# A change to a kernel

A Trainium2 kernel in Tile for eight cores. Each change is traced through the code before it is run; then its result is given, and at the end why.

## The inputs

From the reference program:

~~~python
D_MODEL = 1024
BATCH = 1
SEQ = 1024
DEPTH = 2
CHUNK = 64
LEFT_CHUNKS = 8
BAND = LEFT_CHUNKS + 1
ATTN_HEAD_DIM = 64
ATTN_HEADS = D_MODEL // ATTN_HEAD_DIM
MAX_REL = 256
DN_HEAD_DIM = 128
DN_HEADS = D_MODEL // DN_HEAD_DIM
DN_WIDTH = DN_HEADS * DN_HEAD_DIM
CONV_K = 4
D_FF = 4 * D_MODEL
EPS = 1e-6
N_MIXERS = 2
N_ATTN_LAYERS = (DEPTH + 1) // 2
N_DN_LAYERS = DEPTH // 2
kernel_name = "hybrid_chunk_attn_gated_deltanet_encoder"
_drawn_inputs = setup_float32
def setup_float32(seed: int = 0) -> dict:
    key = jax.random.key(0)
    ks = jax.random.split(key, 18)
    f32 = jnp.float32
    def nrm(k, shape, fan_in, gain=1.0):
        return jax.random.normal(k, shape, f32) * (gain * fan_in ** -0.5)
    def gains(k, shape):
        return 1.0 + 0.02 * jax.random.normal(k, shape, f32)
    NA, NB = N_ATTN_LAYERS, N_DN_LAYERS
    x = jax.random.normal(ks[0], (BATCH, SEQ, D_MODEL), f32)
    attn_norm = gains(ks[1], (NA, D_MODEL))
    attn_w_qkv = nrm(ks[2], (NA, D_MODEL, 3 * D_MODEL), D_MODEL)
    attn_rel_bias = 0.1 * jax.random.normal(ks[3], (NA, ATTN_HEADS, 2 * MAX_REL + 1), f32)
    attn_w_o = nrm(ks[4], (NA, D_MODEL, D_MODEL), D_MODEL)
    dn_norm = gains(ks[5], (NB, D_MODEL))
    dn_w_in = nrm(ks[6], (NB, D_MODEL, 4 * DN_WIDTH + 2 * DN_HEADS), D_MODEL)
    dn_conv_w = nrm(ks[7], (NB, CONV_K, 3 * DN_WIDTH), CONV_K)
    dn_a_log = jnp.log(jax.random.uniform(ks[8], (NB, DN_HEADS), f32, 1.0, 16.0))
    dt = jnp.exp(jax.random.uniform(ks[9], (NB, DN_HEADS), f32,
                                    math.log(1e-3), math.log(1e-1)))
    dn_dt_bias = dt + jnp.log(-jnp.expm1(-dt))
    dn_head_norm = gains(ks[10], (NB, DN_HEAD_DIM))
    dn_w_o = nrm(ks[11], (NB, DN_WIDTH, D_MODEL), DN_WIDTH)
    mlp_norm = gains(ks[12], (DEPTH, D_MODEL))
    mlp_w_up = nrm(ks[13], (DEPTH, D_MODEL, D_FF), D_MODEL)
    mlp_w_down = nrm(ks[14], (DEPTH, D_FF, D_MODEL), D_FF, gain=0.5)
    final_norm = gains(ks[15], (D_MODEL,))
    return {"x": x, "attn_norm": attn_norm, "attn_w_qkv": attn_w_qkv,
            "attn_rel_bias": attn_rel_bias, "attn_w_o": attn_w_o,
            "dn_norm": dn_norm, "dn_w_in": dn_w_in, "dn_conv_w": dn_conv_w,
            "dn_a_log": dn_a_log, "dn_dt_bias": dn_dt_bias, "dn_head_norm": dn_head_norm,
            "dn_w_o": dn_w_o, "mlp_norm": mlp_norm, "mlp_w_up": mlp_w_up,
            "mlp_w_down": mlp_w_down, "final_norm": final_norm}
def setup_float32(seed=0):
    import zlib
    import numpy as np
    out = dict(_drawn_inputs(seed))
    spreads = {}
    factors = {'attn_norm': 8.0,
     'attn_rel_bias': 5.131,
     'dn_norm': 3.475,
     'dn_head_norm': 16.223,
     'mlp_norm': 3.303,
     'final_norm': 8.173}
    for name, (base, spread) in spreads.items():
        noise = np.random.default_rng([zlib.crc32(name.encode()), seed]).standard_normal(out[name].shape)
        drawn = base * np.exp(spread * noise) if base else spread * noise
        out[name] = __import__('jax').numpy.asarray(drawn.astype(out[name].dtype))
    for name, factor in factors.items():
        out[name] = (out[name] * factor).astype(out[name].dtype)
    return out
def setup_inputs():
    return {k: jnp.asarray(v).astype(jnp.bfloat16) for k, v in setup_float32(0).items()}
~~~

## The kernel

This version passes the check below. Parts that the changes do not touch are left out, as marked.

~~~python
import random
import concourse.bass as bass
import concourse.tile as tile
from concourse import mybir
_N = 8
_AX = ("core_a", "core_b", "hbm")
BF = mybir.dt.bfloat16
F16 = mybir.dt.float16
F32 = mybir.dt.float32
AF = mybir.ActivationFunctionType
ALU = mybir.AluOpType
X = mybir.AxisListType.X
NEG = -1.0e30
EPS = 1e-6
def input_shard_spec():
    return {
        "attn_rel_bias": (None, _AX, None),
        "dn_a_log": (None, _AX),
        "dn_dt_bias": (None, _AX),
    }
def kernel(tc, ins, outs):
    nc = tc.nc
    out = outs[0]
    pid = nc.sync.partition_id()
    P = 128
    GROUPS = [list(range(_N))]
    x_in = ins["x"][0]
    wqkv_in = ins["attn_w_qkv"][0]
    win_in = ins["dn_w_in"][0]
    RING = 10
    cpool = tc.alloc_tile_pool(name="const", bufs=1)
    wpool = tc.alloc_tile_pool(name="wring", bufs=RING)
    def ctile(shape, dt, name, bufs=1, tag=None):
        return cpool.tile(shape, dt, name=name, tag=tag or name, bufs=bufs)
    nc.scalar.preload_act_table_set("natural_log_exp_and_others")
    last_dma = [None]
    def wload(kind, layer, c):
        t = wpool.tile([P, 4096], BF, name="wchunk", tag="wchunk")
        if kind == "din":
            src = win_in[:, c * 512:(c + 1) * 512].rearrange("(b p) n -> p b n", p=P)
            v = t[:].rearrange("p (b n) -> p b n", b=8)
        elif kind == "up":
            src = ins["mlp_w_up"][layer][:, c * 512:(c + 1) * 512].rearrange("(b p) n -> p b n", p=P)
            v = t[:].rearrange("p (b n) -> p b n", b=8)
        elif kind == "down":
            src = ins["mlp_w_down"][layer][c * 512:(c + 1) * 512, :].rearrange("(f p) n -> p f n", p=P)
            v = t[:].rearrange("p (f n) -> p f n", f=4)
        elif kind == "wo":
            src = ins["attn_w_o"][0][c * 512:(c + 1) * 512, :].rearrange("(f p) n -> p f n", p=P)
            v = t[:].rearrange("p (f n) -> p f n", f=4)
        else:
            src = ins["dn_w_o"][0][c * 512:(c + 1) * 512, :].rearrange("(f p) n -> p f n", p=P)
            v = t[:].rearrange("p (f n) -> p f n", f=4)
        last_dma[0] = nc.sync.dma_start(out=v, in_=src)
        return v
# ... lines 56 to 71 left out
    ap_ = tc.alloc_tile_pool(name="attn", bufs=1)
    def atile(shape, dt, name, bufs=1):
        return ap_.tile(shape, dt, name=name, tag=name, bufs=bufs)
    pa = tc.alloc_tile_pool(name="psA", bufs=1, space=bass.MemoryType.PSUM)
    def pstile(shape, dt, tag, bufs):
        return pa.tile(shape, dt, name=tag, tag=tag, bufs=bufs)
    def warm(ps, rhs, n):
        for _ in range(n):
            nc.tensor.matmul(ps, lhsT=warmB[:, 0:P], rhs=rhs, start=True, stop=True)
    x_sb = [None] * 8
    wq_raw = atile([P, 3, 8, P], BF, "wq_raw")
    def load_x(t):
        x_sb[t] = ap_.tile([P, 1024], BF, name="x%d" % t, tag="x", bufs=4)
        nc.sync.dma_start(out=x_sb[t][:], in_=x_in[t * P:(t + 1) * P, :])
    def load_wq(w):
        nc.sync.dma_start(out=wq_raw[:, w, :, :],
                          in_=wqkv_in[:, bass.ds(pid * P + w * 1024, P)].rearrange("(b p) n -> p b n", p=P))
# ... lines 89 to 94 left out
    def load_bias():
        for h in range(2):
            src = relsb[0:1, h, 129:130]
            src = bass.AP(tensor=src.tensor, offset=src.offset, ap=[list(src.ap[0]), [1, P], [1, 640]])
            nc.sync.dma_start(out=Fb[:, h, :], in_=src)
        nc.gpsimd.memset(Fb[0:64, :, 0:64], NEG)
        nc.gpsimd.memset(Fb[64:128, :, 576:640], NEG)
# ... lines 102 to 116 left out
    for w in range(3):
        nc.sync.dma_start(out=rows[25 + 4 * w:29 + 4 * w, :], in_=cw_in[:, bass.ds(pid * P + w * 1024, P)])
    x_own = ctile([P, 1024], BF, "x_own", tag="snd3")
    nc.sync.dma_start(out=x_own[:], in_=x_in[bass.ds(pid * P, P), :])
    wab = ctile([P, 8, 16], BF, "wab")
    ab2 = ctile([P, 2], BF, "ab2")
    wf = ctile([P, 1024], BF, "wf")
    wo_t = [wload("wo", 0, c) for c in range(2)]
    with nc.allow_non_contiguous_dma(reason="narrow columns"):
        nc.sync.dma_start(out=wab[:], in_=win_in[:, 4096:4112].rearrange("(b p) n -> p b n", p=P))
    nc.sync.dma_start(out=ab2[:, 0:1], in_=ins["dn_a_log"][0:1, :].partition_broadcast(P))
    nc.sync.dma_start(out=ab2[:, 1:2], in_=ins["dn_dt_bias"][0:1, :].partition_broadcast(P))
    up_t = {0: [wload("up", 0, c) for c in range(RING - 2)]}
    nc.sync.dma_start(out=wf[:], in_=ins["final_norm"][:].partition_broadcast(P))
    vecA = ctile([P, 8], F32, "vecA")
    vecs = ctile([P, 48], F32, "vecs")
    wq = atile([P, 3, 8, P], F16, "wq")
    hT = [atile([P, 8, 512], BF, "hT%d" % i) for i in range(2)]
    qpad = [[atile([P, 512], F16, "qp%d%d" % (h, i)) for i in range(2)] for h in range(2)]
    kT = atile([P, 1024], F16, "kT")
    V = atile([P, 8, P], F16, "V")
# ... lines 138 to 142 left out
    rs8 = atile([P, 8], F32, "rs8")
    sa = _Sched({"m": 4, "s": 2, "Sn": 4, "Pm": 5, "PT": 4, "ot": 3, "junk": 1, "D": 1})
    op = sa.op
    MM = 0.513e-3
    at = {}
    def a_square(t):
        junk = atile([P, 1024], BF, "junk", 1)
        nc.scalar.activation(out=junk[:], in_=x_sb[t][:], func=AF.Square, accum_out=ssq[:, t:t + 1])
    def a_flip(t):
        at["x", t] = pstile([P, 8, P], BF, "m", 4)
        for b in range(8):
            nc.tensor.transpose(at["x", t][:, b, :], x_sb[t][:, b * P:(b + 1) * P], identB[:])
    def a_vec():
        at["v"] = pstile([P, 1024], BF, "m", 4)
        nc.tensor.transpose(at["v"][:, 0:8], rowsA[:], identB[0:8, 0:8])
    def a_fold(w):
        (nc.gpsimd if w == 2 else nc.vector).tensor_tensor(
            out=wq[:, w, :, :], in0=wq_raw[:, w, :, :], in1=vecA[:].unsqueeze(2).to_broadcast([P, 8, P]), op=ALU.mult)
    def a_warm(n):
        if n == 0:
            at["warm"] = pstile([P, 512], F32, "m", 4)
        for _ in range(2):
            nc.tensor.matmul(at["warm"][:], lhsT=warmB[:, 0:P], rhs=warmB[:], start=True, stop=True)
    XR = [3.9, 4.8, 7.7, 8.5, 10.9, 11.7, 12.5, 13.3]
    WR = {1: 6.95, 0: 10.0, 2: 15.2}
# ... lines 168 to 171 left out
    op("DVE", 0.11, lambda: nc.vector.tensor_copy(vecA[:], at["v"][:, 0:8]), ["vp"], ["vecA"], [("m", "vp")])
# ... lines 173 to 177 left out
        op("DVE", 0.6, lambda t=t: nc.vector.tensor_copy(hT[t // 4][:, :, (t % 4) * P:(t % 4 + 1) * P], at["x", t][:]),
           [("xf", t)], [("hT", t)], [("m", "xf", t)])
    def a_D(i):
        at["D", i] = atile([P, 4, P], F32, "D", 1)
        (nc.gpsimd if i else nc.vector).tensor_tensor(
            out=at["D", i][:], in0=identF[:].unsqueeze(1).to_broadcast([P, 4, P]),
            in1=rs8[:, 4 * i:4 * i + 4].unsqueeze(2).to_broadcast([P, 4, P]), op=ALU.mult)
    def a_rbm(i):
        at["rbp", i] = pstile([P, 512], F32, "m", 4)
        nc.tensor.matmul(at["rbp", i][:], lhsT=onesF[:], rhs=at["D", i][:].rearrange("p a b -> p (a b)"), start=True,
                         stop=True)
    def a_rbc(i):
        at["rb", i] = atile([P, 512], F32, "rb%d" % i)
        nc.scalar.copy(at["rb", i][:], at["rbp", i][:])
    def a_proj(i, w, hh):
        if hh == 0:
            at["pj", i, w] = pstile([P, 512], F32, "m", 4)
        for b in range(4 * hh, 4 * hh + 4):
            nc.tensor.matmul(at["pj", i, w][:], lhsT=wq[:, w, b, :], rhs=hT[i][:, b, :], start=(b == 0), stop=(b == 7))
    def a_q(i, h):
        sl = slice(64 * h, 64 * h + 64)
        nc.vector.scalar_tensor_tensor(out=qpad[h][i][sl, :], in0=at["pj", i, 0][sl, :], scalar=0.125,
                                       in1=at["rb", i][sl, :], op0=ALU.mult, op1=ALU.mult)
    def a_v(t):
        i, t4 = t // 4, t % 4
        if t4 % 2 == 0:
            at["vp", t // 2] = pstile([P, 2, P], F32, "m", 4)
        for b in range(8):
            nc.tensor.matmul(at["vp", t // 2][:, t % 2, :], lhsT=hT[i][:, b, t4 * P:(t4 + 1) * P], rhs=wq[:, 2, b, :],
                             start=(b == 0), stop=(b == 7))
# ... lines 208 to 221 left out
        op("DVE", 0.6, lambda i=i: nc.vector.tensor_tensor(out=kT[:, i * 512:(i + 1) * 512], in0=at["pj", i, 1][:],
                                                           in1=at["rb", i][:], op=ALU.mult),
           [("pj", i, 1, 1), ("rb", i)], [("kT", i)], [("m", "pj", i, 1)])
# ... lines 225 to 231 left out
    def a_score(t, h):
        kb0 = max(0, t - 4)
        n = t - kb0 + 1
        if t < 4:
            if h == 0:
                at["S2", t] = pstile([P, 1024], F32, "s", 2)
            S = at["S", t, h] = at["S2", t][:, 512 * h:512 * h + 512]
        else:
            S = at["S", t, h] = pstile([P, 1024], F32, "s", 2)
# ... lines 241 to 244 left out
    def a_bias(t, h, n):
        at["Sn", t, h] = atile([P, 640], F32, "Sn", 4)
        at["nm", t, h] = atile([P, 1], F32, "nm", 8)
        nc.vector.tensor_tensor_reduce(out=at["Sn", t, h][:, 0:n * P], in0=at["S", t, h][:, 0:n * P],
                                       in1=Fb[:, h, n * P - 1::-1], scale=-1.0, scalar=3.0e38, op0=ALU.add, op1=ALU.min,
                                       accum_out=at["nm", t, h][:])
    def a_exp(t, h, n):
        at["Pm", t, h] = atile([P, 640], F16, "Pm", 5)
        at["rsum", t, h] = atile([P, 1], F32, "rsum", 8)
        nc.scalar.activation(out=at["Pm", t, h][:, 0:n * P], in_=at["Sn", t, h][:, 0:n * P], func=AF.Exp,
                             bias=at["nm", t, h][:], scale=-1.0, accum_out=at["rsum", t, h][:])
    def a_rec(t, h):
        at["rr", t, h] = atile([P, 1], F32, "rr", 8)
        nc.vector.reciprocal(at["rr", t, h][:], at["rsum", t, h][:])
    def a_pflip(t, h, n):
        at["tp", t, h] = pstile([P, 8, P], F16, "m", 4)
        for i in range(n):
            nc.tensor.transpose(at["tp", t, h][:, i, :], at["Pm", t, h][:, i * P:(i + 1) * P], identH[:])
    def a_pcopy(t, h, n):
        at["PT", t, h] = atile([P, 5, P], F16, "PT", 4)
        nc.vector.tensor_copy(at["PT", t, h][:, 0:n, :], at["tp", t, h][:, 0:n, :])
    def a_val(t, h, n):
        kb0 = max(0, t - 4)
        if h == 0:
            at["o", t] = pstile([P, 2, 64], F32, "m", 4)
        for i in range(n):
            nc.tensor.matmul(at["o", t][:, h, :], lhsT=at["PT", t, h][:, i, :], rhs=V[:, kb0 + i, h * 64:h * 64 + 64],
                             start=(i == 0), stop=(i == n - 1))
    def a_norm(t, h):
        if ("ok", t) not in at:
            at["ok", t] = atile([P, P], BF, "o_tok", 3)
        nc.scalar.mul(at["ok", t][:, h * 64:h * 64 + 64], at["o", t][:, h, :], at["rr", t, h][:])
    def a_oflip(t):
        at["of", t] = pstile([P, P], BF, "m", 4)
        nc.tensor.transpose(at["of", t][:], at["ok", t][:], identB[:])
    for t in range(8):
        n = t - max(0, t - 4) + 1
        for h in range(2):
            u = (t, h)
            SB = ("s", t) if t < 4 else ("s",) + u
# ... lines 285 to 300 left out
        op("DVE", 0.13, lambda t=t: nc.vector.tensor_copy(o_all[:, t * P:(t + 1) * P], at["of", t][:]), [("of", t)],
           [("oa", t)], [("m", "w", "of", t)])
    ENG = mybir.EngineType
    with tc.manual_schedule(engines={ENG.PE, ENG.Activation, ENG.DVE, ENG.Pool}):
        sa.run(3000); print("ATEND", sa.end)
    def vec_rest():
        vps = pstile([P, 1024], BF, "m", 4)
        nc.tensor.transpose(vps[:, 0:37], rows[0:37, :], identB[0:37, 0:37])
        nc.vector.tensor_copy(vecs[:, 0:37], vps[:, 0:37])
# ... lines 310 to 318 left out
    for w in range(3):
        for j in range(4):
            nc.gpsimd.tensor_scalar(out=cdiag[:, w, j, :], in0=identF[:], scalar1=vecs[:, 25 + 4 * w + j:26 + 4 * w + j],
                                    scalar2=1.0, op0=ALU.mult, op1=ALU.mult)
    pa.release()
    ap_.release()
    def a2a(dst, src):
        with tc.collective(replica_groups=GROUPS, shared_outs=[dst], sems=1) as cc:
            (recv,) = cc.sems
            cc.remote_dma_broadcast_einops(dst, src, remote_sem=recv, rearrange="R p (S t) -> S p R t")
            return cc.wait_inc(recv, 16, acquire=[dst])
    oT = ctile([P, 8, P], BF, "oT", tag="snd0")
    a2a(oT[:], o_all[:])
    pb = tc.alloc_tile_pool(name="psB", bufs=8, space=bass.MemoryType.PSUM, reuse_waits="tile")
    def bank(shape=None, dt=F32):
        return pb.tile(shape or [P, 512], dt, name="bk", tag="bk", bufs=8)
    wps = bank()
    warm(wps[:], o_all[:, 512:1024], 8)
    def out_proj(wt, oT_, resT, vm, nm_):
        xnT = ctile([P, 8, P], F32, nm_ + "T")
# ... lines 339 to 352 left out
        return xnT, xwT, sq
    def mlp_up(layer, xwT, r2=None):
        aT = ctile([P, 32, P], BF, "aT")
        for c in range(8):
            if c >= len(up_t[layer]):
                up_t[layer].append(wload("up", layer, c))
            wt = up_t[layer][c]
            ps = bank([P, 4, P])
            for f in range(4):
                for b in range(8):
                    nc.tensor.matmul(ps[:, f, :], lhsT=wt[:, b, f * P:(f + 1) * P], rhs=xwT[:, b, :],
                                     start=(b == 0), stop=(b == 7))
            r = ctile([P, 4, P], BF, "relu", 3)
            nc.scalar.activation(out=r[:], in_=ps[:], func=AF.Relu)
            r_ = r
            if r2 is not None:
                r_ = ctile([P, 4, P], BF, "relu2", 2)
                nc.gpsimd.tensor_tensor(out=r_[:], in0=r[:], in1=r2[:].unsqueeze(1).to_broadcast([P, 4, P]),
                                        op=ALU.mult)
            nc.vector.tensor_tensor(out=aT[:, c * 4:(c + 1) * 4, :], in0=r[:], in1=r_[:], op=ALU.mult)
        return aT
# ... lines 374 to 376 left out
        nc.tensor.matmul(ssp[:], lhsT=onesB[:], rhs=sq1[:, b, :], start=(b == 0), stop=(b == 7))
    r2 = ctile([P, P], F32, "r2")
    nc.vector.tensor_scalar(out=r2[:], in0=ssp[:], scalar1=1.0 / 1024, scalar2=EPS, op0=ALU.mult, op1=ALU.add)
    nc.vector.reciprocal(r2[:], r2[:])
    aT = mlp_up(0, x1w, r2)
    yb = [bank([P, 4, P]) for _ in range(2)]
    dts_ = [wload("down", 0, c) for c in range(8)]
    order = [(c, f, cb) for c in range(6) for f in range(4) for cb in range(8)]
    order += [(c, f, qd * 2 + cb) for qd in range(4) for c in (6, 7) for f in range(4) for cb in range(2)]
    for (c, f, cb) in order:
        ff = c * 4 + f
        nc.tensor.matmul(yb[cb // 4][:, cb % 4, :], lhsT=dts_[c][:, f, cb * P:(cb + 1) * P], rhs=aT[:, ff, :],
                         start=(ff == 0 and cb % 4 == 0), stop=(ff == 31), skip_group_check=True)
    din_t = {c: wload("din", 0, c) for c in (2, 3, 0, 1, 4, 5, 6, 7)}
    dp = tc.alloc_tile_pool(name="dn", bufs=1, reuse_waits="tile")
    def dtile(shape, dt, name, bufs=1):
        return dp.tile(shape, dt, name=name, tag=name, bufs=bufs)
    jge = dtile([P, P], BF, "jge")
    nc.gpsimd.memset(jge[:], 1.0)
    nc.gpsimd.affine_select(out=jge[:], in_=jge[:], compare_op=ALU.is_ge, fill=0.0, base=0, pattern=[[1, P]],
                            channel_multiplier=-1)
    jgt = dtile([P, P], BF, "jgt")
# ... lines 399 to 402 left out
    nc.gpsimd.memset(mcap[:], 0.0)
    nc.gpsimd.affine_select(out=mcap[:], in_=mcap[:], compare_op=ALU.is_ge, fill=NEG, base=0, pattern=[[1, P]],
                            channel_multiplier=-1)
    lm = dtile([P, 7, P], BF, "lm")
# ... lines 407 to 430 left out
    zT = dtile([P, 1024], BF, "zT")
    ab = dtile([P, 8, 2], F32, "ab")
# ... lines 433 to 446 left out
    nc.scalar.activation(out=nega[:], in_=abf[:, 0:1], func=AF.Exp)
    nc.vector.tensor_scalar(out=nega[:], in0=nega[:], scalar1=-1.0, scalar2=None, op0=ALU.mult)
    G = 4
    T = 256
    o_dn = ctile([P, 1024], BF, "o_dn", tag="snd1")
    W2 = [P, 2, P]
    env = {}
    sch = _Sched({"m": 8})
    op = sch.op
    MM = 0.513e-3
    def ts(eng, out_, in_, s1, op0, s2=None, op1=None):
        kw = {} if op1 is None else {"op1": op1}
        eng.tensor_scalar(out=out_, in0=in_, scalar1=s1, scalar2=s2, op0=op0, **kw)
    def stt(out_, in0, s, in1, op0, op1):
        nc.vector.scalar_tensor_tensor(out=out_, in0=in0, scalar=s, in1=in1, op0=op0, op1=op1)
    def tt(eng, out_, in0, in1, op_):
        eng.tensor_tensor(out=out_, in0=in0, in1=in1, op=op_)
    x2T = ctile([P, 8, P], F32, "x2T")
    sq2 = ctile([P, 8, P], BF, "x1sq")
    x2w = ctile([P, 8, P], BF, "x2w", tag="x1w")
    rd = ctile([P, P], F32, "rd")
    rdc = ctile([P, 1], F32, "rdc")
    for qd in range(4):
# ... lines 470 to 477 left out
    def ssq_row():
        env["sr"] = bank([P, 132])
        for b in range(8):
            nc.tensor.matmul(env["sr"][:, 0:P], lhsT=onesB[:], rhs=sq2[:, b, :], start=(b == 0), stop=(b == 7))
        for b in range(8):
            nc.tensor.matmul(env["sr"][:, P:P + 1], lhsT=sq2[:, b, :], rhs=onesB[:, 0:1], start=(b == 0), stop=(b == 7))
# ... lines 484 to 490 left out
    snd = [ctile([P, 1024], BF, "snd%d" % w) for w in range(4)]
    sab = ctile([P, 16], F32, "sab")
    X2W = [("x2w", q_) for q_ in range(4)]
    def ab_mm():
        env["ab"] = bank([P, 16])
        for b in range(8):
            nc.tensor.matmul(env["ab"][:], lhsT=x2w[:, b, :], rhs=wab[:, b, :], start=(b == 0), stop=(b == 7))
    op("PE", 0.5, ab_mm, X2W, ["abp"], ["ab"])
    op("DVE", 0.1, lambda: ts(nc.vector, sab[:].rearrange("p (s t) -> p t s", t=2),
                              env["ab"][:].rearrange("p (t s) -> p t s", t=2), rdc[:], ALU.mult), ["abp", "rdc"], ["sab"],
       ["ab"])
    def send(i, dst, src):
        cc.remote_dma_broadcast_einops(dst, src, remote_sem=cc.sems[i], rearrange="R p (S t) -> S p R t")
        env["arrived"] = cc.wait_inc(cc.sems[i], 16, acquire=[dst])
    def proj(w, hf, h4):
        if h4 == 0:
            env["pj", w, hf] = bank([P, 4, P])
        for b in range(8):
            nc.tensor.matmul(env["pj", w, hf][:, h4, :], lhsT=din_t[2 * w + hf][:, b, h4 * P:(h4 + 1) * P],
                             rhs=x2w[:, b, :], start=(b == 0), stop=(b == 7))
    op("NET", 1.6, lambda: send(4, ab[:], sab[:]), ["sab"], ["abs"])
    dsts = [p_[:, 32:1056].rearrange("p (r t) -> p r t", r=8) for p_ in pr] + [zT[:].rearrange("p (r t) -> p r t", r=8)]
    prev = []
    for w in (1, 0, 2, 3):
        for hf in range(2):
            for h4 in range(4):
                op("PE", 8 * P * MM, lambda w=w, hf=hf, h4=h4: proj(w, hf, h4), (prev or X2W), [("pj", w, hf, h4)],
                   [("pj", w, hf)])
                prev = [("pj", w, hf, h4)]
            op("DVE", 0.6, lambda w=w, hf=hf: tt(nc.vector, snd[w][:, hf * 512:(hf + 1) * 512].rearrange("p (a t) -> p a t", a=4),
                                                 env["pj", w, hf][:], rd[:].unsqueeze(1).to_broadcast([P, 4, P]), ALU.mult),
               [("pj", w, hf, 3), "rd"], [("snd", w, hf)], [("pj", w, hf)])
        op("NET", 1.8, lambda w=w: send(w, dsts[w], snd[w][:]), [("snd", w, 0), ("snd", w, 1)], [("rx", w)])
    op("DVE", 0.13, lambda: ts(nc.vector, av[:], ab[:, :, 0], abf[:, 1:2], ALU.add), ["abs"], ["av"])
    op("DVE", 0.08, lambda: stt(aneg[:], av[:], -1.0, av[:], ALU.mult, ALU.min), ["av"], ["an"])
    op("ACT", 0.1, lambda: nc.scalar.activation(out=aneg[:], in_=aneg[:], func=AF.Exp), ["an"], ["an1"])
    op("ACT", 0.1, lambda: nc.scalar.activation(out=aneg[:], in_=aneg[:], func=AF.Ln, bias=1.0), ["an1"], ["an2"])
    op("DVE", 0.08, lambda: stt(av[:], av[:], 0.0, aneg[:], ALU.max, ALU.add), ["an2", "av"], ["sp"])
    op("DVE", 0.13, lambda: ts(nc.vector, g[:], av[:], nega[:], ALU.mult), ["sp"], ["g"])
    op("ACT", 0.1, lambda: nc.scalar.activation(out=beta[:], in_=ab[:, :, 1], func=AF.Exp, scale=-1.0), ["abs"], ["b0"])
    op("DVE", 0.07, lambda: ts(nc.vector, beta[:], beta[:], 1.0, ALU.add), ["b0"], ["b1"])
    op("DVE", 0.12, lambda: nc.vector.reciprocal(beta[:], beta[:]), ["b1"], ["beta"])
    def gcum():
        env["gp"] = bank([P, 512])
        nc.tensor.matmul(env["gp"][:, 0:8], lhsT=utF[:], rhs=g[:], start=True, stop=True)
    op("PE", 0.1, gcum, ["g"], ["gp"], ["gp"])
    op("DVE", 0.07, lambda: nc.vector.tensor_copy(gcc[:], env["gp"][:, 0:8]), ["gp"], ["gcc"], ["gp"])
    op("ACT", 0.1, lambda: nc.scalar.activation(out=egc[:], in_=gcc[:], func=AF.Exp), ["gcc"], ["egc"])
    for hf in range(2):
        sl = slice(hf * 4, hf * 4 + 4)
        def grow(hf=hf):
            ps = env["gr", hf] = bank([P, 4, P])
            for k in range(4):
                nc.tensor.matmul(ps[:, k, :], lhsT=g[:, 4 * hf + k:4 * hf + k + 1].to_broadcast([P, P]), rhs=utF[:],
                                 start=True, stop=True)
        def gdif(k, hf=hf):
            if k == 0:
                env["dif", hf] = ctile([P, 4, P], F32, "dif%d" % hf, tag=("xT", "x1T")[hf])
            stt(env["dif", hf][:, k, :], env["gr", hf][:, k, :], gcc[:, 4 * hf + k:4 * hf + k + 1], mcap[:],
                ALU.subtract, ALU.min)
# ... lines 551 to 554 left out
        op("DVE", 0.07, lambda hf=hf, sl=sl: nc.vector.tensor_copy(gl[:, sl], env["gr", hf][:, :, P - 1]), [("gr", hf)],
           [("gl", hf)], [("gr", hf)])
# ... lines 557 to 563 left out
    def group(gi):
        ch = slice(2 * gi, 2 * gi + 2)
        hf = gi // 2
        e = {}
        K = lambda *a: (gi,) + a
        def conv(w):
            e["c", w] = bank([P, T])
            for j in range(4):
                nc.tensor.matmul(e["c", w][:], lhsT=cdiag[:, w, j, :], rhs=pr[w][:, 29 + gi * T + j:29 + gi * T + j + T],
                                 start=(j == 0), stop=(j == 3))
        def tanh(w):
            e["th", w] = dtile([P, T], BF, "th", 4)
            nc.scalar.activation(out=e["th", w][:], in_=e["c", w][:], func=AF.Tanh, scale=0.5)
        def silu(w):
            e["s", w] = dtile([P, T], BF, "s2_%d" % w, 4)
            stt(e["s", w][:], e["th", w][:], 1.0, e["c", w][:], ALU.add, ALU.mult)
        def square(w):
            e["q", w] = dtile([P, T], BF, "sqr%d" % w, 3)
            nc.scalar.square(e["q", w][:], e["s", w][:])
        for w in (1, 0, 2):
            op("PE", 4 * T * MM, lambda w=w: conv(w), [("rx", w)], [K("c", w)], [K("c", w)])
            op("ACT", 0.26, lambda w=w: tanh(w), [K("c", w), "an2", "b0"], [K("th", w)], [K("c", w)])
            op("DVE", 0.34, lambda w=w: silu(w), [K("th", w)], [K("s", w)], [K("c", w)])
            if w < 2:
                op("ACT", 0.31, lambda w=w: square(w), [K("s", w)], [K("q", w)])
        def ssum():
            e["sk"] = bank([P, 4])
            for w in (1, 0):
                for k in range(2):
                    nc.tensor.matmul(e["sk"][:, w * 2 + k:w * 2 + k + 1], lhsT=e["q", w][:, k * P:(k + 1) * P],
                                     rhs=onesB[:, 0:1], start=True, stop=True)
            for n_ in ("skh", "r2c", "srt"):
                e[n_] = dtile([P, 4], F32, n_, 4)
            for n_ in ("sc", "nsc", "vsc", "fq", "so", "fo"):
                e[n_] = dtile([P, 2], F32, n_, 4)
        op("PE", 0.2, ssum, [K("q", 0), K("q", 1)], [K("sk")], [K("sk")])
        op("DVE", 0.07, lambda: ts(nc.vector, e["skh"][:], e["sk"][:], 4 * EPS, ALU.add), [K("sk")], [K("skh")], [K("sk")])
        op("DVE", 0.09, lambda: nc.vector.reciprocal(e["r2c"][:], e["skh"][:]), [K("skh")], [K("r2c")])
        op("DVE", 0.07, lambda: tt(nc.vector, e["sc"][:], beta[:, ch], e["r2c"][:, 2:4], ALU.mult), [K("r2c"), "beta"],
           [K("sc")])
        op("POOL", 0.98, lambda: tt(nc.gpsimd, e["srt"][:], e["skh"][:], half[:, 0:4], ALU.pow), [K("skh")], [K("srt")])
        op("DVE", 0.07, lambda: ts(nc.vector, e["nsc"][:], e["sc"][:], -1.0, ALU.mult), [K("sc")], [K("nsc")])
        op("DVE", 0.07, lambda: ts(nc.vector, e["vsc"][:], e["srt"][:, 2:4], 0.5, ALU.mult), [K("srt")], [K("vsc")])
        op("DVE", 0.07, lambda: stt(e["fq"][:], e["srt"][:, 0:2], DNS, e["r2c"][:, 0:2], ALU.mult, ALU.mult), [K("srt")],
           [K("fq")])
        def gram(q):
            w = 1 - q
            e["g", q] = bank(W2)
            for k in range(2):
                ksl = slice(k * P, (k + 1) * P)
                nc.tensor.matmul(e["g", q][:, k, :], lhsT=e["s", 1][:, ksl], rhs=e["s", w][:, ksl], start=True, stop=True)
        def nmul(k):
            if k == 0:
                e["NT"] = dtile(W2, BF, "NT", 4)
            stt(e["NT"][:, k, :], e["g", 0][:, k, :], e["sc"][:, k:k + 1], dti[:, 2 * gi + k, :], ALU.mult, ALU.mult)
        def qkmul():
            e["qkT"] = dtile(W2, BF, "qkT", 4)
            tt(nc.vector, e["qkT"][:], e["g", 1][:], dti[:, ch, :], ALU.mult)
        def mtmul():
            e["mt"] = dtile(W2, BF, "mt", 4)
            tt(nc.vector, e["mt"][:], e["NT"][:], lm[:, 0, :].unsqueeze(1).to_broadcast(W2), ALU.mult)
        def ysub():
            e["Y"] = dtile(W2, BF, "Y", 4)
            tt(nc.vector, e["Y"][:], identB[:].unsqueeze(1).to_broadcast(W2), e["mt"][:], ALU.subtract)
        def ctmul(l):
            e["ct", l] = dtile(W2, BF, "ct%d" % l, 4)
            tt(nc.gpsimd, e["ct", l][:], e["NT"][:], lm[:, l, :].unsqueeze(1).to_broadcast(W2), ALU.mult)
# ... lines 631 to 640 left out
        def xflip():
            e["xt"] = bank(W2, BF)
            for k in range(2):
                nc.tensor.transpose(e["xt"][:, k, :], e["Y"][:, k, :], identB[:])
        def xcopy():
            e["X"] = dtile(W2, BF, "X", 4)
            nc.vector.tensor_copy(e["X"][:], e["xt"][:])
        op("PE", 2 * P * MM, xflip, [K("Y", 0)], [K("xt")], [K("xt")])
        op("DVE", 0.2, xcopy, [K("xt")], [K("X", 0)], [K("xt")])
        def tflip():
            e["tk"] = bank([P, 4, P], BF)
            e["rhs"] = dtile([P, 2, 2 * P], BF, "rhs", 4)
            e["kd"] = dtile(W2, BF, "kd", 4)
            for k in range(2):
                nc.tensor.transpose(e["tk"][:, k, :], e["s", 2][:, k * P:(k + 1) * P], identB[:])
                nc.tensor.transpose(e["tk"][:, 2 + k, :], e["s", 1][:, k * P:(k + 1) * P], identB[:])
# ... lines 657 to 665 left out
        def qegm():
            e["qeg"] = dtile(W2, BF, "qeg", 4)
            tt(nc.gpsimd, e["qeg"][:], e["s", 0][:].rearrange("p (c t) -> p c t", c=2), egr[:, ch, :], ALU.mult)
        def eglm():
            e["eglI"] = dtile(W2, BF, "eglI", 4)
            tt(nc.gpsimd, e["eglI"][:], identB[:].unsqueeze(1).to_broadcast(W2), egl[:, ch].unsqueeze(2).to_broadcast(W2),
               ALU.mult)
        op("POOL", 0.62, qegm, [K("s", 0), ("egr", hf)], [K("qeg")])
        op("POOL", 0.57, eglm, ["egl"], [K("eglI")])
        def lev_a(l):
            e["ta", l] = bank(W2)
            for k in range(2):
                nc.tensor.matmul(e["ta", l][:, k, :], lhsT=e["ct", l][:, k, :], rhs=e["X"][:, k, :], start=True, stop=True)
        def lev_c(l):
            e["T", l] = dtile(W2, BF, "T1", 8)
            nc.scalar.copy(e["T", l][:], e["ta", l][:])
        def lev_b(l):
            b = 1 << l
            ps = e["tb", l] = bank([P, 2, 2, 64])
            Y, T1 = e["Y"], e["T", l]
            for k in range(2):
                if l < 6:
                    rv = T1[:, k, :].rearrange("p (n two b) -> p n two b", two=2, b=b)[:, :, 0, :]
                    nc.tensor.matmul(ps[:, 0, k, :].rearrange("p (n b) -> p n b", b=b), lhsT=Y[:, k, :], rhs=rv,
                                     start=True, stop=True)
                rv = Y[:, k, :].rearrange("p (n two b) -> p n two b", two=2, b=b)[:, :, 1, :]
                nc.tensor.matmul(ps[:, 1, k, :].rearrange("p (n b) -> p n b", b=b), lhsT=T1[:, k, :], rhs=rv,
                                 start=True, stop=True)
        def lev_s(l, y):
            b = 1 << l
            t_ = (e["Y"] if y else e["X"])[:].rearrange("p c (n two b) -> p (c n) two b", two=2, b=b)[:, :, y, :]
            tt(nc.vector, t_, t_, e["tb", l][:, y, :, :].rearrange("p c (n b) -> p (c n) b", b=b), ALU.subtract)
        for l in range(1, 7):
            op("PE", 2 * P * MM, lambda l=l: lev_a(l), [K("X", l - 1), K("ct", l)], [K("ta", l)], [K("ta", l)])
            op("ACT", 0.26, lambda l=l: lev_c(l), [K("ta", l)], [K("T", l)], [K("ta", l)])
            op("PE", 2 * P * MM, lambda l=l: lev_b(l), [K("T", l), K("Y", l - 1)], [K("tb", l)], [K("tb", l)])
            if l < 6:
                op("DVE", 0.2, lambda l=l: lev_s(l, 0), [K("tb", l), K("X", l - 1)], [K("X", l)], [K("tb", l)])
            op("DVE", 0.2, lambda l=l: lev_s(l, 1), [K("tb", l)], [K("Y", l)], [K("tb", l)])
        def uwmm():
            e["up"] = bank([P, 2, 2 * P])
            e["uw"] = dtile([P, 2, 2 * P], BF, "uw", 4)
            for k in range(2):
                nc.tensor.matmul(e["up"][:, k, :], lhsT=e["Y"][:, k, :], rhs=e["rhs"][:, k, :], start=True, stop=True)
        op("PE", 4 * P * MM, uwmm, [K("Y", 6)] + [K(n_, k) for n_ in ("rv", "rk") for k in range(2)], [K("up")], [K("up")])
        for k in range(2):
            op("ACT", 0.25, lambda k=k: nc.scalar.mul(e["uw"][:, k, P:2 * P], e["up"][:, k, P:2 * P], e["nsc"][:, k:k + 1]),
               [K("up"), K("nsc")], [K("w", k)], [K("up")])
            op("DVE", 0.26, lambda k=k: ts(nc.vector, e["uw"][:, k, 0:P], e["up"][:, k, 0:P], e["sc"][:, k:k + 1], ALU.mult),
               [K("up")], [K("u", k)], [K("up")])
        def aqmm(q):
            ps = e["aq", q] = bank(W2)
            if q == 0:
                e["AQ"] = dtile([P, 2, 2, P], BF, "AQ", 4)
            for k in range(2):
                nc.tensor.matmul(ps[:, k, :], lhsT=identB[:], rhs=(e["qeg"] if q else e["eglI"])[:, k, :], start=True,
                                 stop=False)
                nc.tensor.matmul(ps[:, k, :], lhsT=e["uw"][:, k, P:2 * P], rhs=(e["qkT"] if q else e["kd"])[:, k, :],
                                 start=False, stop=True)
        op("PE", 4 * P * MM, lambda: aqmm(0), [K("w", 0), K("w", 1), K("eglI"), K("kd", 0), K("kd", 1)], [K("aq", 0)],
           [K("aq", 0)])
        op("DVE", 0.33, lambda: nc.vector.tensor_copy(e["AQ"][:, 0], e["aq", 0][:]), [K("aq", 0)], [K("A")], [K("aq", 0)])
        op("PE", 4 * P * MM, lambda: aqmm(1), [K("aq", 0), K("qeg"), K("qkT")], [K("aq", 1)], [K("aq", 1)])
        op("ACT", 0.26, lambda: nc.scalar.copy(e["AQ"][:, 1], e["aq", 1][:]), [K("aq", 1)], [K("Q")], [K("aq", 1)])
        def smm(k):
            c = 2 * gi + k
            ps = env["sp", c] = bank([P, P])
            nc.tensor.matmul(ps[:], lhsT=e["kd"][:, k, :], rhs=e["uw"][:, k, 0:P], start=True, stop=(c == 0))
            if c > 0:
                nc.tensor.matmul(ps[:], lhsT=e["AQ"][:, 0, k, :], rhs=env["S", c - 1][:], start=False, stop=True)
        def scopy(c):
            env["S", c] = dtile([P, P], BF, "St", 8)
            nc.vector.tensor_copy(env["S", c][:], env["sp", c][:])
        def omm(k):
            c = 2 * gi + k
            if k == 0:
                e["ob"] = bank(W2)
            nc.tensor.matmul(e["ob"][:, k, :], lhsT=e["qkT"][:, k, :], rhs=e["uw"][:, k, 0:P], start=True, stop=(c == 0))
            if c > 0:
                nc.tensor.matmul(e["ob"][:, k, :], lhsT=e["AQ"][:, 1, k, :], rhs=env["S", c - 1][:], start=False, stop=True)
        def osq(k):
            jk = dtile([P, P], BF, "jk", 2)
            nc.scalar.activation(out=jk[:], in_=e["ob"][:, k, :], func=AF.Square, accum_out=e["so"][:, k:k + 1])
# ... lines 749 to 758 left out
        def norm_():
            tt(nc.vector, e["so"][:], e["so"][:], e["fq"][:], ALU.mult)
            tt(nc.vector, e["so"][:], e["so"][:], e["fq"][:], ALU.mult)
            ts(nc.vector, e["so"][:], e["so"][:], 1.0 / 128, ALU.mult, EPS, ALU.add)
        def scale_o(k):
            e["og", k] = dtile([P, P], BF, "og", 4)
            nc.scalar.mul(e["og", k][:], e["ob"][:, k, :], e["fo"][:, k:k + 1])
        def oflip(k):
            if k == 0:
                e["ot"] = bank(W2, BF)
            nc.tensor.transpose(e["ot"][:, k, :], e["og", k][:], identB[:])
        op("DVE", 0.6, norm_, [K("so", 0), K("so", 1), K("fq")], [K("so2")])
        op("POOL", 0.98, lambda: tt(nc.gpsimd, e["so"][:], e["so"][:], mhalf[:, 0:2], ALU.pow), [K("so2")], [K("so3")])
        op("DVE", 0.07, lambda: stt(e["fo"][:], e["so"][:], 0.5, e["fq"][:], ALU.mult, ALU.mult), [K("so3")], [K("fo")])
        for k in range(2):
            op("ACT", 0.25, lambda k=k: scale_o(k), [K("fo")] + ([K("og", 0)] if k else []), [K("og", k)], [K("ob")])
            op("PE", P * MM, lambda k=k: oflip(k), [K("og", k)] + ([K("ot", 0)] if k else []), [K("ot", k)], [K("ot")])
        tsl = slice(gi * T, (gi + 1) * T)
        op("DVE", 0.34, lambda: stt(o_dn[:, tsl].rearrange("p (c t) -> p c t", c=2), e["ot"][:], v_hn,
                                    zT[:, tsl].rearrange("p (c t) -> p c t", c=2), ALU.mult, ALU.mult),
           [K("ot", 0), K("ot", 1), ("z", gi)], [K("done")], [K("ot")])
        def ztanh():
            e["zt"] = dtile([P, T], BF, "zt", 2)
            nc.scalar.activation(out=e["zt"][:], in_=zT[:, tsl], func=AF.Tanh, scale=0.5)
        op("ACT", 0.26, ztanh, [("rx", 3), "an2", "b0"], [K("zt")])
        op("DVE", 0.34, lambda: stt(zT[:, tsl], e["zt"][:], 1.0, zT[:, tsl], ALU.add, ALU.mult), [K("zt")], [("z", gi)])
    for gi in range(G):
        group(gi)
    ENG = mybir.EngineType
    with tc.collective(replica_groups=GROUPS, shared_outs=[t[:] for t in pr] + [zT[:], ab[:]], sems=5) as cc:
        with tc.manual_schedule(engines={ENG.PE, ENG.Activation, ENG.DVE, ENG.Pool}):
            sch.run(600); print("DNEND", sch.end)
    def wload_late(*a):
        t = wload(*a)
        tc.add_manual_dep(last_dma[0].ins, env["arrived"].ins.name,
                          mybir.DependencyInfo(mybir.DependencyClass.Sync, mybir.DependencyReason.DATA),
                          reason="exchanges first")
        return t
    wo2 = [wload_late("wo2", 0, c) for c in range(2)]
    up_t[1] = [wload_late("up", 1, c) for c in range(RING - 2)]
# ... lines 799 to 838 left out
    fp = tc.alloc_tile_pool(name="fin", bufs=1)
    every = [fp.tile([P, 8, 512], BF, name="every%d" % i) for i in range(2)]
# ... lines 841 to 850 left out
    for g_ in range(2):
        nc.sync.dma_start(out=out[0, :, g_ * 512:(g_ + 1) * 512].rearrange("(r p) f -> p r f", p=P), in_=every[g_][:])
    fp.release()
    pb.release()
    wpool.release()
    cpool.release()
DNS = 128.0 ** -0.5
class _Sched:
    SAME = {"PE": 0.0, "ACT": 0.12, "DVE": 0.12, "POOL": 0.12}
    def __init__(self, banks, cross=0.17):
        self.ops, self.writer, self.banks, self.cross = [], {}, banks, cross
    def op(self, eng, cost, fn, r, w, banks=(), ready=0.0):
        n = dict(i=len(self.ops), eng=eng, cost=cost, fn=fn, r=list(r), w=list(w), banks=list(banks), ready=ready)
        self.ops.append(n)
        for k in w:
            self.writer[k] = n
    def plan(self, prio):
        ops = self.ops
        left = {b: len(u) for b, u in self.users.items()}
        bank_end = dict.fromkeys(left, 0.0)
        open_, slots = set(), {c: [0.0] * n for c, n in self.banks.items()}
        cls = lambda b: b[0] if isinstance(b, tuple) and b[0] in slots else "m"
        free, order, t_of = {}, [], {}
        wait = [len(n["deps"]) for n in ops]
        est = [n["ready"] for n in ops]
        avail = [n["i"] for n in ops if not n["deps"]]
        while len(order) < len(ops):
            best, bt = None, 0.0
# ... lines 879 to 920 left out
    def run(self, tries=1):
        ops, self.users = self.ops, {}
        for n in ops:
            n["deps"] = list({self.writer[k]["i"]: self.writer[k] for k in n["r"]}.values())
            n["succ"] = []
            for b in n["banks"]:
                self.users.setdefault(b, []).append(n)
        for u in self.users.values():
            for n in u[1:]:
                if u[0] not in n["deps"]:
                    n["deps"].append(u[0])
        for n in ops:
            for d in n["deps"]:
                d["succ"].append(n)
        def tail(n):
            if "tail" not in n:
                n["tail"] = n["cost"] + max([tail(s) + self.cross for s in n["succ"]], default=0.0)
            return n["tail"]
        base = [tail(n) for n in ops]
        rng = random.Random(1)
        self.end, order, prio = None, None, base
        for k in range(tries):
            p = prio if k == 0 else [v + rng.uniform(-1, 1) * rng.choice((0, 0, 2, 6)) for v in prio]
            e, o = self.plan(p)
            if e is not None and (self.end is None or e < self.end):
                self.end, order, prio = e, o, p
        assert order is not None, "no free buffer"
        for i in order:
            ops[i]["fn"]()
~~~

## The check

Each version is built for the chip and then run in the instruction-level simulator with its race detector on. The run must end, and the outputs must be finite and agree with the reference within bounds. A version can fail by a data race, a semaphore race, a deadlock, NaN or inf, wrong values, a read of memory that it has not written, or a refusal by the build. The simulator fills memory that was never written with NaN and refuses most reads of bytes that still belong to an earlier tile. Tile gives a tile its slot at its first write; tiles of one tag take their slots in the order in which the code first writes them, while other ready work may be reordered; a deadlock over slots is found when the kernel is built.

## Change 1, to the kernel above

~~~diff
--- before.py
+++ after.py
@@ -34,8 +34,8 @@
         return cpool.tile(shape, dt, name=name, tag=tag or name, bufs=bufs)
     nc.scalar.preload_act_table_set("natural_log_exp_and_others")
     last_dma = [None]
-    def wload(kind, layer, c):
-        t = wpool.tile([P, 4096], BF, name="wchunk", tag="wchunk")
+    def wload(kind, layer, c, pool=None):
+        t = (pool or wpool).tile([P, 4096], BF, name="wchunk", tag="wchunk")
         if kind == "din":
             src = win_in[:, c * 512:(c + 1) * 512].rearrange("(b p) n -> p b n", p=P)
             v = t[:].rearrange("p (b n) -> p b n", b=8)
@@ -126,8 +126,7 @@
         nc.sync.dma_start(out=wab[:], in_=win_in[:, 4096:4112].rearrange("(b p) n -> p b n", p=P))
     nc.sync.dma_start(out=ab2[:, 0:1], in_=ins["dn_a_log"][0:1, :].partition_broadcast(P))
     nc.sync.dma_start(out=ab2[:, 1:2], in_=ins["dn_dt_bias"][0:1, :].partition_broadcast(P))
-    up_t = {0: [wload("up", 0, c) for c in range(RING - 2)]}
-    nc.sync.dma_start(out=wf[:], in_=ins["final_norm"][:].partition_broadcast(P))
+    up_t = {0: [wload("up", 0, c) for c in range(RING - 3)]}
     vecA = ctile([P, 8], F32, "vecA")
     vecs = ctile([P, 48], F32, "vecs")
     wq = atile([P, 3, 8, P], F16, "wq")
@@ -329,6 +328,9 @@
             return cc.wait_inc(recv, 16, acquire=[dst])
     oT = ctile([P, 8, P], BF, "oT", tag="snd0")
     a2a(oT[:], o_all[:])
+    wx = tc.alloc_tile_pool(name="wx", bufs=9, reuse_waits="tile")
+    up_t[0].append(wload("up", 0, 7, wx))
+    dts_ = [wload("down", 0, c, wx) for c in range(8)]
     pb = tc.alloc_tile_pool(name="psB", bufs=8, space=bass.MemoryType.PSUM, reuse_waits="tile")
     def bank(shape=None, dt=F32):
         return pb.tile(shape or [P, 512], dt, name="bk", tag="bk", bufs=8)
@@ -380,7 +382,6 @@
     nc.vector.reciprocal(r2[:], r2[:])
     aT = mlp_up(0, x1w, r2)
     yb = [bank([P, 4, P]) for _ in range(2)]
-    dts_ = [wload("down", 0, c) for c in range(8)]
     order = [(c, f, cb) for c in range(6) for f in range(4) for cb in range(8)]
     order += [(c, f, qd * 2 + cb) for qd in range(4) for c in (6, 7) for f in range(4) for cb in range(2)]
     for (c, f, cb) in order:
@@ -388,6 +389,8 @@
         nc.tensor.matmul(yb[cb // 4][:, cb % 4, :], lhsT=dts_[c][:, f, cb * P:(cb + 1) * P], rhs=aT[:, ff, :],
                          start=(ff == 0 and cb % 4 == 0), stop=(ff == 31), skip_group_check=True)
     din_t = {c: wload("din", 0, c) for c in (2, 3, 0, 1, 4, 5, 6, 7)}
+    nc.sync.dma_start(out=wf[:], in_=ins["final_norm"][:].partition_broadcast(P))
+    wx.release()
     dp = tc.alloc_tile_pool(name="dn", bufs=1, reuse_waits="tile")
     def dtile(shape, dt, name, bufs=1):
         return dp.tile(shape, dt, name=name, tag=name, bufs=bufs)
@@ -451,7 +454,7 @@
     o_dn = ctile([P, 1024], BF, "o_dn", tag="snd1")
     W2 = [P, 2, P]
     env = {}
-    sch = _Sched({"m": 8})
+    sch = _Sched({"m": 8, "th": 4, "q0": 3, "q1": 3, "zt": 2, "og": 4, "T1": 8})
     op = sch.op
     MM = 0.513e-3
     def ts(eng, out_, in_, s1, op0, s2=None, op1=None):
@@ -508,19 +511,22 @@
         for b in range(8):
             nc.tensor.matmul(env["pj", w, hf][:, h4, :], lhsT=din_t[2 * w + hf][:, b, h4 * P:(h4 + 1) * P],
                              rhs=x2w[:, b, :], start=(b == 0), stop=(b == 7))
-    op("NET", 1.6, lambda: send(4, ab[:], sab[:]), ["sab"], ["abs"])
+    def exchange(i, dst, src, r, w):
+        op("NET", 0.75, lambda: send(i, dst, src), r, [("tx", i)], ready=9.0, bonus=100)
+        op(("LINK", i), 1.3, lambda: None, [("tx", i)], [w])
+    exchange(4, ab[:], sab[:], ["sab"], "abs")
     dsts = [p_[:, 32:1056].rearrange("p (r t) -> p r t", r=8) for p_ in pr] + [zT[:].rearrange("p (r t) -> p r t", r=8)]
     prev = []
     for w in (1, 0, 2, 3):
         for hf in range(2):
             for h4 in range(4):
                 op("PE", 8 * P * MM, lambda w=w, hf=hf, h4=h4: proj(w, hf, h4), (prev or X2W), [("pj", w, hf, h4)],
-                   [("pj", w, hf)])
+                   [("pj", w, hf)], ready=max(0.0, 3.2 * ((1, 0, 2, 3).index(w) * 2 + hf) - 12.0), bonus=100)
                 prev = [("pj", w, hf, h4)]
             op("DVE", 0.6, lambda w=w, hf=hf: tt(nc.vector, snd[w][:, hf * 512:(hf + 1) * 512].rearrange("p (a t) -> p a t", a=4),
                                                  env["pj", w, hf][:], rd[:].unsqueeze(1).to_broadcast([P, 4, P]), ALU.mult),
-               [("pj", w, hf, 3), "rd"], [("snd", w, hf)], [("pj", w, hf)])
-        op("NET", 1.8, lambda w=w: send(w, dsts[w], snd[w][:]), [("snd", w, 0), ("snd", w, 1)], [("rx", w)])
+               [("pj", w, hf, 3), "rd"], [("snd", w, hf)], [("pj", w, hf)], bonus=100)
+        exchange(w, dsts[w], snd[w][:], [("snd", w, 0), ("snd", w, 1)], ("rx", w))
     op("DVE", 0.13, lambda: ts(nc.vector, av[:], ab[:, :, 0], abf[:, 1:2], ALU.add), ["abs"], ["av"])
     op("DVE", 0.08, lambda: stt(aneg[:], av[:], -1.0, av[:], ALU.mult, ALU.min), ["av"], ["an"])
     op("ACT", 0.1, lambda: nc.scalar.activation(out=aneg[:], in_=aneg[:], func=AF.Exp), ["an"], ["an1"])
@@ -582,10 +588,10 @@
             nc.scalar.square(e["q", w][:], e["s", w][:])
         for w in (1, 0, 2):
             op("PE", 4 * T * MM, lambda w=w: conv(w), [("rx", w)], [K("c", w)], [K("c", w)])
-            op("ACT", 0.26, lambda w=w: tanh(w), [K("c", w), "an2", "b0"], [K("th", w)], [K("c", w)])
-            op("DVE", 0.34, lambda w=w: silu(w), [K("th", w)], [K("s", w)], [K("c", w)])
+            op("ACT", 0.26, lambda w=w: tanh(w), [K("c", w), "an2", "b0"], [K("th", w)], [K("c", w), ("th", gi, w)])
+            op("DVE", 0.34, lambda w=w: silu(w), [K("th", w)], [K("s", w)], [K("c", w), ("th", gi, w)])
             if w < 2:
-                op("ACT", 0.31, lambda w=w: square(w), [K("s", w)], [K("q", w)])
+                op("ACT", 0.31, lambda w=w: square(w), [K("s", w)], [K("q", w)], [("q%d" % w, gi)])
         def ssum():
             e["sk"] = bank([P, 4])
             for w in (1, 0):
@@ -596,7 +602,7 @@
                 e[n_] = dtile([P, 4], F32, n_, 4)
             for n_ in ("sc", "nsc", "vsc", "fq", "so", "fo"):
                 e[n_] = dtile([P, 2], F32, n_, 4)
-        op("PE", 0.2, ssum, [K("q", 0), K("q", 1)], [K("sk")], [K("sk")])
+        op("PE", 0.2, ssum, [K("q", 0), K("q", 1)], [K("sk")], [K("sk"), ("q0", gi), ("q1", gi)])
         op("DVE", 0.07, lambda: ts(nc.vector, e["skh"][:], e["sk"][:], 4 * EPS, ALU.add), [K("sk")], [K("skh")], [K("sk")])
         op("DVE", 0.09, lambda: nc.vector.reciprocal(e["r2c"][:], e["skh"][:]), [K("skh")], [K("r2c")])
         op("DVE", 0.07, lambda: tt(nc.vector, e["sc"][:], beta[:, ch], e["r2c"][:, 2:4], ALU.mult), [K("r2c"), "beta"],
@@ -697,8 +703,8 @@
             tt(nc.vector, t_, t_, e["tb", l][:, y, :, :].rearrange("p c (n b) -> p (c n) b", b=b), ALU.subtract)
         for l in range(1, 7):
             op("PE", 2 * P * MM, lambda l=l: lev_a(l), [K("X", l - 1), K("ct", l)], [K("ta", l)], [K("ta", l)])
-            op("ACT", 0.26, lambda l=l: lev_c(l), [K("ta", l)], [K("T", l)], [K("ta", l)])
-            op("PE", 2 * P * MM, lambda l=l: lev_b(l), [K("T", l), K("Y", l - 1)], [K("tb", l)], [K("tb", l)])
+            op("ACT", 0.26, lambda l=l: lev_c(l), [K("ta", l)], [K("T", l)], [K("ta", l), ("T1", gi, l)])
+            op("PE", 2 * P * MM, lambda l=l: lev_b(l), [K("T", l), K("Y", l - 1)], [K("tb", l)], [K("tb", l), ("T1", gi, l)])
             if l < 6:
                 op("DVE", 0.2, lambda l=l: lev_s(l, 0), [K("tb", l), K("X", l - 1)], [K("X", l)], [K("tb", l)])
             op("DVE", 0.2, lambda l=l: lev_s(l, 1), [K("tb", l)], [K("Y", l)], [K("tb", l)])
@@ -771,8 +777,8 @@
         op("POOL", 0.98, lambda: tt(nc.gpsimd, e["so"][:], e["so"][:], mhalf[:, 0:2], ALU.pow), [K("so2")], [K("so3")])
         op("DVE", 0.07, lambda: stt(e["fo"][:], e["so"][:], 0.5, e["fq"][:], ALU.mult, ALU.mult), [K("so3")], [K("fo")])
         for k in range(2):
-            op("ACT", 0.25, lambda k=k: scale_o(k), [K("fo")] + ([K("og", 0)] if k else []), [K("og", k)], [K("ob")])
-            op("PE", P * MM, lambda k=k: oflip(k), [K("og", k)] + ([K("ot", 0)] if k else []), [K("ot", k)], [K("ot")])
+            op("ACT", 0.25, lambda k=k: scale_o(k), [K("fo")] + ([K("og", 0)] if k else []), [K("og", k)], [K("ob"), ("og", gi, k)])
+            op("PE", P * MM, lambda k=k: oflip(k), [K("og", k)] + ([K("ot", 0)] if k else []), [K("ot", k)], [K("ot"), ("og", gi, k)])
         tsl = slice(gi * T, (gi + 1) * T)
         op("DVE", 0.34, lambda: stt(o_dn[:, tsl].rearrange("p (c t) -> p c t", c=2), e["ot"][:], v_hn,
                                     zT[:, tsl].rearrange("p (c t) -> p c t", c=2), ALU.mult, ALU.mult),
@@ -780,8 +786,8 @@
         def ztanh():
             e["zt"] = dtile([P, T], BF, "zt", 2)
             nc.scalar.activation(out=e["zt"][:], in_=zT[:, tsl], func=AF.Tanh, scale=0.5)
-        op("ACT", 0.26, ztanh, [("rx", 3), "an2", "b0"], [K("zt")])
-        op("DVE", 0.34, lambda: stt(zT[:, tsl], e["zt"][:], 1.0, zT[:, tsl], ALU.add, ALU.mult), [K("zt")], [("z", gi)])
+        op("ACT", 0.26, ztanh, [("rx", 3), "an2", "b0"], [K("zt")], [("zt", gi)])
+        op("DVE", 0.34, lambda: stt(zT[:, tsl], e["zt"][:], 1.0, zT[:, tsl], ALU.add, ALU.mult), [K("zt")], [("z", gi)], [("zt", gi)])
     for gi in range(G):
         group(gi)
     ENG = mybir.EngineType
@@ -859,8 +865,8 @@
     SAME = {"PE": 0.0, "ACT": 0.12, "DVE": 0.12, "POOL": 0.12}
     def __init__(self, banks, cross=0.17):
         self.ops, self.writer, self.banks, self.cross = [], {}, banks, cross
-    def op(self, eng, cost, fn, r, w, banks=(), ready=0.0):
-        n = dict(i=len(self.ops), eng=eng, cost=cost, fn=fn, r=list(r), w=list(w), banks=list(banks), ready=ready)
+    def op(self, eng, cost, fn, r, w, banks=(), ready=0.0, bonus=0.0):
+        n = dict(i=len(self.ops), eng=eng, cost=cost, fn=fn, r=list(r), w=list(w), banks=list(banks), ready=ready, bonus=bonus)
         self.ops.append(n)
         for k in w:
             self.writer[k] = n
@@ -936,7 +942,7 @@
             if "tail" not in n:
                 n["tail"] = n["cost"] + max([tail(s) + self.cross for s in n["succ"]], default=0.0)
             return n["tail"]
-        base = [tail(n) for n in ops]
+        base = [tail(n) + n["bonus"] for n in ops]
         rng = random.Random(1)
         self.end, order, prio = None, None, base
         for k in range(tries):
~~~

### Trace

1. The diff in order.
 - `wload` gains `pool`; tag `wchunk` may now sit in a second pool.
 - `up_t[0]` preloads 7 chunks rather than 8 (`RING - 3`); the `wf` load leaves this place.
 - A pool `wx` (9 bufs of [128, 4096] BF, `reuse_waits="tile"`) follows `a2a`; it takes up chunk 7 and the eight down chunks.
 - The old `dts_` line goes; after `din_t` come the `wf` load and `wx.release()`.
 - `_Sched` for the second layer gets classes `th`, `q0`, `q1`, `zt`, `og`, `T1`.
 - `exchange` splits each send into a NET op and a `("LINK", i)` op; `ready` and `bonus` are given.
 - Bank lists of tanh, silu, square, ssum, lev_c, lev_b, scale_o, oflip, ztanh and the z product gain the new classes.
 - `op` stores `bonus`; `base` adds it.

2. Does every up and down chunk exist before its reader? `up_t[0]` holds chunks 0..6, then the `append` puts chunk 7 at index 7. In `mlp_up(0, ...)`, `c >= len(up_t[layer])` is 0>=8, 4>=8, 7>=8: never true. `dts_` has 8 entries and is defined ahead of the matmuls with `dts_[c]`. The views are the same shapes, since only the pool differs.

3. Ring slots. wring holds wo 0,1 and up 0..6: 9 of 10. The din loads go 2,3,0,1,4,5,6,7: chunk 2 takes the free slot, 3 and 0 wait for wo 0,1, and 1,4,5,6,7 wait for up 0..4. All those readers (`out_proj`, `mlp_up`) come before and need no din chunk. Then `wo2` takes the slots of up 5,6, and `up_t[1]` takes the eight din slots, whose readers are `proj`. `wload_late` waits for `env["arrived"]`, and the sends need no late load. In `wx`, 1 + 8 = 9 tiles fill 9 bufs, so none is recycled. No cycle is found here.

4. Does `wx` fit? 9 × 8192 = 73728 bytes per partition, in the place that `ap_` left. The larger printed `ap_` tiles: x 8192, wq_raw 6144, wq 6144, hT 16384, qp 4096, kT 2048, V 2048, Sn 10240, Pm 6400, PT 5120, D 2048, rb 4096, o_tok 768, junk 2048: sum 75776, with Fb and the small tiles (rs8, nm, rsum, rr) still to add. So `wx` is smaller than a pool that already fitted at the same level. `dp` is allocated after `wx.release()`, so the two do not add up. `pb` is a PSUM pool opened after `wx` and released after it. The printed lines state no stack order across two memories, and SBUF pools alone still nest properly.

5. Early overwrite: may up chunk 7 land on attention data still being read? `ap_.release()` precedes, and the pool asks for waits per tile; Tile orders a new tile after the accessors of the bytes it takes. The Trainium skill's DMA page says that two DMAs on one queue are not ordered by it, so this needs a semaphore, and Tile emits those for slot reuse. Could that wait block the SP queue while attention needs it? Attention's loads are all coded before, and `a2a` too.

6. The other side of the reuse: `dp` tiles now lie over down weights. A Pool memset into a `dp` tile that lies over down weights must wait for down matmuls. Those need `aT`, which needs the Pool's `relu2` products. Could the Pool queue put the memset first and deadlock? The products are earlier in the code, and the memset is not ready until the slot is released, so ready work does not put it ahead.

7. Remote writes into `dp`: peers write `pr`, `zT` and `ab`, which may now cover down weights that a slow core is still reading. What orders them? `tc.collective(... shared_outs=[t[:] for t in pr] + [zT[:], ab[:]], sems=5)` declares these as shared outputs, and a collective has ready signals that peers wait for. Those signals follow local accesses of the bytes as any write would. A core's readiness needs its own earlier work, down matmuls included, and through `oT` the peers' sends of the first `a2a`, but nothing from this collective, so no ring of cores forms.

8. `wf`: is it read before the new place? Its bytes are const tile `wf`, alone under its tag. It carries `final_norm`, whose use belongs after layer 2. No printed line between old and new place reads it; some lines there are left out. No other tile holds its slot, and the din loads, which may stand ahead of it, drain in step 3.

9. Scheduler classes. `cls` returns `b[0]` only when it is a slot name. `K(...)` begins with an integer, `("pj", ...)` and `("gr", hf)` are no slot names, so these stay in `m`. Counts against tiles: th 4/4, sqr0 and sqr1 3/3, zt 2/2, og 4/4, T1 8/8. First user is the writer in each case: `tanh`, `square`, `lev_c`, `scale_o`, `ztanh`; last user is the only printed reader: `silu`, `ssum`, `lev_b`, `oflip`, the z product. An order planned with these limits asks for no slot that Tile lacks. NT, mt, Y, X, kd have 4 bufs for 4 groups, St 8 for 8 chunks. `jk` has 2, written and released on ACT alone.

10. Could the new classes jam the plan? `square` for q1 may hold groups 0,1,2 and for q0 groups 1,2,3: groups 1 and 2 hold both and `ssum` can go. `th`, `T1`, `og` and `zt` holders each wait for one op that takes no further slot of the same class.

11. `exchange`: the NET op writes `("tx", i)`, and LINK writes the key that consumers read, `"abs"` or `("rx", w)`. `lambda: None` emits nothing, so the emitted order has the send ahead of its readers, as `conv` reads `("rx", w)`. Arguments are function parameters, so no late binding occurs. Semaphores are `cc.sems[0..4]`, one per transfer, each awaited at 16. The plan is seeded with `random.Random(1)`, so it comes out the same in every build.

12. Bonus 100 against the banks: might `proj` take all 8 banks while `rd` still waits for `ssq_row`? Eight halves make 8 `pj` banks, and each closes only at the product reading `"rd"`. The PE chain costs about 2.1 per half, so the `ready` values 0, 0, 0, 0, 0.8, 4.0, 7.2, 10.4 hold it back little. If `ssq_row` becomes ready after the last `x2w`, it might starve and the assert `no free buffer` could fire. The ops of `sq2`, `x2w`, `ssq_row` and the choice in `plan` are left out, so this stays open. Every halt of `proj` for any `X2W` leaves PE free to `ssq_row`.

13. `base` adds `n["bonus"]`, default 0.0, so `sa` is unaltered. Priority changes order only; operands and PSUM accumulation flags stay as they were. The PSUM page of the Trainium skill makes a bank shared by two engines the hazard; each `bk` tile still has its own bank.

14. Forecast: no certain fault is found. The riskiest new access is a peer's write into `pr` or `zT` over down weights, closed by `shared_outs=[t[:] for t in pr] + [zT[:], ab[:]]` with Tile's slot waits. The plan jam of step 12 is only possible. The version is expected to pass.

Verdict before the run: it passes the check (chance of passing: 80 in 100).

### Result

The version passed the check.

## Why change 1 passed

A near version deadlocked:

~~~text
concourse.bass_interp.DeadlockException: Deadlock detected!
Tile zt_2212 (needed by I-2213, InstActivation from kernel.py::788) is waiting for a slot of tag 'zt' (without tag= or offset=, a tile's tag is its name) of pool 'dn' (bufs=2); all of that tag's slots are held by zt_2180, zt_2202.
Tile wchunk_3371 (needed by I-3372, InstDMACopy from kernel.py::54) is waiting for a slot of tag 'wchunk' (without tag= or offset=, a tile's tag is its name) of pool 'wring' (bufs=10); all of that tag's slots are held by wchunk_2944, wchunk_2946, wchunk_2948, wchunk_2950, wchunk_2952, wchunk_2954, wchunk_2956, wchunk_2958, wchunk_2960, wchunk_2962.
[cut]
~~~

From that version to this one (the hunks that bear on the fault; 4 others are left out):

~~~diff
--- before.py
+++ after.py
@@ -455,5 +455,5 @@
     W2 = [P, 2, P]
     env = {}
-    sch = _Sched({"m": 8})
+    sch = _Sched({"m": 8, "th": 4, "q0": 3, "q1": 3, "zt": 2, "og": 4, "T1": 8})
     op = sch.op
     MM = 0.513e-3
@@ -787,6 +787,6 @@
             e["zt"] = dtile([P, T], BF, "zt", 2)
             nc.scalar.activation(out=e["zt"][:], in_=zT[:, tsl], func=AF.Tanh, scale=0.5)
-        op("ACT", 0.26, ztanh, [("rx", 3), "an2", "b0"], [K("zt")])
-        op("DVE", 0.34, lambda: stt(zT[:, tsl], e["zt"][:], 1.0, zT[:, tsl], ALU.add, ALU.mult), [K("zt")], [("z", gi)])
+        op("ACT", 0.26, ztanh, [("rx", 3), "an2", "b0"], [K("zt")], [("zt", gi)])
+        op("DVE", 0.34, lambda: stt(zT[:, tsl], e["zt"][:], 1.0, zT[:, tsl], ALU.add, ALU.mult), [K("zt")], [("z", gi)], [("zt", gi)])
     for gi in range(G):
         group(gi)
~~~

The easiest place to break is the emission order inside `tc.manual_schedule`, where each listed engine keeps the order that `_Sched` emits. `ztanh` writes `dtile([P, T], BF, "zt", 2)`, so only two groups may hold a `zt` tile; a slot is freed once the DVE product that reads `e["zt"][:]` is done.

The near version had `_Sched({"m": 8})` and no banks on either op, so its plan could put a third `ztanh` ahead of that product. Its message shows this state: `zt_2212`, needed by I-2213, waits while `zt_2180` and `zt_2202` hold both slots. Likely the product that would free one stands behind work that needs ACT to get past I-2213; the message does not name that op. The `wchunk_3371` line is likely a consequence.

In this version `"zt": 2` and `("zt", gi)` on both ops make the plan count the slots: the first user is `ztanh`, the last the product. The printed `cls` and `slots` show the classes; the rest of `plan` is left out.

The kernel before the change also had no `zt` class. Only its chosen order protected it, likely; the change gives the planner new priorities and times (`bonus=100`, `ready`, the LINK ops), which likely moved that order; neither order is printed. The deciding rule, slots per tag with a deadlock found at build, comes from the check's text and the message.

On a chip. No chip run of this version is shown, and a pass in the simulator leaves that open.

The trace in hindsight. The forecast was right. Step 9 decided it: "zt 2/2", with "An order planned with these limits asks for no slot that Tile lacks"; step 10 adds that no `zt` holder needs a second slot. The result settles step 12's doubt for this build: the assert on `no free buffer` did not fire. It also settles the space in step 4 and the ring in step 3. Steps 9 and 10 rest on the unseen part of `plan`; step 8 on left-out readers of `wf`; step 6 on a guess about the builder's ordering of the memset, and step 7 on one about ready signals. The trace did not say that the change's new priorities and ready times are likely what made the class necessary.

To carry over. When a change alters priorities or ready times in a planner whose order is then fixed per engine, check that each rotating tag with fewer buffers than users is either counted by the planner from its writer to its last reader, with the same number of slots as the pool, or safe without that, like `jk`, which is written and released on ACT alone.
